# A change to a kernel

A Trainium2 kernel in raw Bass. Each change is traced through the code before it is run; then its result is given, and at the end why.

## The inputs

From the reference program:

~~~python
D_MODEL = 1024
BATCH = 1
SEQ = 256
DEPTH = 2
HEAD_DIM = 64
ATTN_Q_HEADS = D_MODEL // (2 * HEAD_DIM)
ATTN_KV_HEADS = max(1, ATTN_Q_HEADS // 4)
RET_HEADS = D_MODEL // (2 * HEAD_DIM)
ATTN_WIDTH = ATTN_Q_HEADS * HEAD_DIM
KV_WIDTH = ATTN_KV_HEADS * HEAD_DIM
RET_WIDTH = RET_HEADS * HEAD_DIM
MIX_WIDTH = ATTN_WIDTH + RET_WIDTH
IN_SPLITS = (ATTN_WIDTH,
             ATTN_WIDTH + KV_WIDTH,
             ATTN_WIDTH + 2 * KV_WIDTH,
             ATTN_WIDTH + 2 * KV_WIDTH + RET_WIDTH,
             ATTN_WIDTH + 2 * KV_WIDTH + 2 * RET_WIDTH,
             ATTN_WIDTH + 2 * KV_WIDTH + 3 * RET_WIDTH)
IN_WIDTH = ATTN_WIDTH + 2 * KV_WIDTH + 4 * RET_WIDTH
WINDOW = 128
ATTN_BLOCK = 128
RET_CHUNK = 128
ROPE_THETA = 10000.0
RET_THETA = 10000.0
D_FF = ((8 * D_MODEL // 3 + 127) // 128) * 128
LN_EPS = 1e-5
GN_EPS = 1e-6
DEEPNORM_ALPHA = (2 * DEPTH) ** 0.25
DEEPNORM_BETA = (8 * DEPTH) ** -0.25
A_HEADS = 6
A_NOPE = 64
A_ROPE = 32
A_V = 64
def setup_inputs(seed=0):
    out = dict(first_inputs(seed))
    for name, value in second_inputs(seed + 1).items():
        if name != "x":
            out[name + "_2"] = value
    return out
def setup_inputs(seed=0):
    import zlib
    import numpy as np
    out = dict(_drawn_inputs(seed))
    spreads = {}
    factors = {'attn_sinks': 8.0, 'b_ada_2': 5.918, 'q_norm_g_2': 8.0, 'kv_norm_g_2': 8.0}
    for name, (base, spread) in spreads.items():
        noise = np.random.default_rng([zlib.crc32(name.encode()), seed]).standard_normal(out[name].shape)
        drawn = base * np.exp(spread * noise) if base else spread * noise
        out[name] = __import__('jax').numpy.asarray(drawn.astype(out[name].dtype))
    for name, factor in factors.items():
        out[name] = (out[name] * factor).astype(out[name].dtype)
    return out
~~~

## The kernel

This version passes the check below. Parts that the changes do not touch are left out, as marked.

~~~python
import math
from contextlib import ExitStack
import numpy as np
import concourse.bass as bass
from concourse import mybir
F32 = mybir.dt.float32
F32R = mybir.dt.float32r
ALU = mybir.AluOpType
ACT = mybir.ActivationFunctionType
AX_X = mybir.AxisListType.X
P = 128
S = 256
TT = S // P
D = 1024
KT = D // P
HD = 64
DEPTH = 2
F = 2816
FU = 256
ROUNDS = F // FU
TAIL = 4
UNIT = KT * FU
HALF = 512
ALPHA = (2 * DEPTH) ** 0.25
LN_EPS = 1e-5
GN_EPS = 1e-6
RMS_EPS = 1e-6
NEG = -1e30
TAKEN = -3e38
TOPK = min(256, S // 4)
TOPK_PARTS = 4
A_TILE, B_TILE = 0, 1
ATTN1_HEADS, KV1_HEADS, RET_HEADS = 8, 2, 8
QA, KA, VA, QR, KR, VR, GR = 0, 512, 640, 768, 1280, 1792, 2304
IN1 = 2816
A_HEADS, A_NOPE, A_ROPE, B_HEADS, C_HEADS, IDX_HEADS = 6, 64, 32, 6, 4, 8
A_HD = A_NOPE + A_ROPE
CQ, CKV, KROPE, QB, KB, VB, QC, KC, VC, QI, KI, WI, GATE = (
    0, 768, 1024, 1056, 1440, 1824, 2208, 2464, 2720, 2976, 3488, 3552, 3560)
Q_LORA, KV_LORA = 768, 256
R_CQ, R_CKV = 0, 768
R_QA, R_VA = 0, 576
R_KI2, R_KI, R_WI, R_VB, R_KR = 1024, 1088, 1152, 1160, 1544
R_VC = 1576
R_ROW = 1832
C_QI, C_KI, C_QKB, C_QKC = 0, 4, 5, 11
C_TILES = 15
MOD = 3 * D
MOD_CHUNKS = 16
MOD_STEPS = MOD_CHUNKS // 2
MOD_W = MOD // MOD_CHUNKS
STAGES = [("ffn", 0, 1), ("mix1", 0, 2), ("ffn", 0, 3), ("ffn", 1, 1), ("mix1", 1, 2), ("ffn", 1, 3),
          ("mix2", 0, 0), ("mix2", 1, 0)]
FIRST2, LAST = 6, 7
KIND = [k for k, _, _ in STAGES]
LAYER = [l for _, l, _ in STAGES]
STEPS = {"W": [(0, (0, 1, 2, 3)), (1, (0, 1)), (1, (2, 3))],
# ... lines 58 to 60 left out
RET_STEPS = [(0, 0), (0, 1), (1, 1)]
IDX_STEPS = [(0, (0, 1, 2, 3)), (1, (0, 1)), (1, (2, 3))]
GROUP_HEADS = {"W": 8, "A": 6, "B": 6, "C": 4}
GROUP_COL = {"W": 0, "A": 0, "B": 384, "C": 768}
YPARTS = {"mix1": [(0, 1, 2, 3), (4, 5, 6, 7)], "mix2": [(0, 1, 2), (3, 4, 5), (6, 7)]}
BLOCKS = {"mix1": {"KV": ([("KV", 0)], 0, 256, (4, 4), (0, 256)),
# ... lines 67 to 79 left out
TURNED = {("QB", 0): (4, C_QKB, 2), ("QB", 1): (5, C_QKB + 2, 2), ("QB", 2): (4, C_QKB + 4, 2),
# ... lines 81 to 84 left out
    kind, l, n = STAGES[s]
# ... lines 86 to 112 left out
FIRST_UNITS, FIRST_KS = 2, 4
def xt(s, i):
    return [("xt", s, i, h) for h in range(2)]
def halves(s, name, kinds=("hi", "lo")):
    return [(kind, s, name, h) for h in range(2) for kind in kinds]
OPENING = {"ffn": [("gu", 0, 0), ("gu", 0, 1), ("gu", 1, 0)], "mix1": [("KV", 0), ("QA", 0), ("QA", 1)],
           "mix2": [("L0", 0), ("L0", 1), ("L1", 0)]}
def ffn_jobs(s):
    gu = lambda r, i: [("gu", s, r, i, h) for h in range(2)]
    down = lambda r, i: [("down", s, r, i)]
    if s == 0:
        first = lambda ks: [("first", s, p) for p in ks]
        jobs = [("xt", s, 0, 0), ("xt", s, 1, 0)] + first(range(4)) + gu(0, 0)[:1] + first((4, 5)) + [("xt", s, 0, 1)]
        jobs += gu(0, 1)[:1] + first((6, 7)) + [("xt", s, 1, 1)] + gu(0, 0)[1:] + gu(0, 1)[1:]
        jobs += gu(1, 0)[:1] + [("ht", s, 0)] + gu(1, 0)[1:] + [("params", s)] + gu(1, 1)
    else:
        jobs = gu(0, 0)[:1] + halves(s, ("gu", 1, 1)) + gu(0, 0)[1:] + gu(1, 0)[:1] + xt(s, 1) + halves(s, ("gu", 2, 0))
        jobs += gu(1, 0)[1:] + gu(0, 1) + [("params", s)]
        jobs += gu(1, 1)[:1] + [("ht", s, 0)] + gu(1, 1)[1:]
    lag = 0
    for r in range(2, ROUNDS):
        jobs += gu(r, 0) + [("ht", s, r - 1)]
        if r > 2:
            jobs += [("spread", s, r - 3), ("modrow", s, r - 3)]
        if r < 2 + MOD_STEPS:
            jobs += [("modsum", s, r - 2)]
        jobs += gu(r, 1)
        if lag < ROUNDS - TAIL:
            jobs += down(lag, 0) + down(lag, 1)
            lag += 1
        if r < 2 + MOD_STEPS:
            jobs += [("modsplit", s, r - 2)]
        if r == 4 and s == FIRST2 - 1:
            jobs += [("modload", FIRST2)]
        if r == 6 and s == FIRST2 - 1:
            jobs += [("fold", FIRST2)]
    if s == FIRST2 - 1:
        jobs += [("gains", FIRST2)]
    tail = list(range(ROUNDS - TAIL, ROUNDS))
    jobs += down(tail[0], 0) + down(tail[1], 0) + [("ht", s, ROUNDS - 1)] + down(tail[2], 0) + down(tail[3], 0)
    jobs += [("norm", s, 0)]
    for r in tail[:-1]:
        jobs += down(r, 1)
    return jobs + xt(s + 1, 0) + down(tail[-1], 1) + [("norm", s, 1)]
def row(s, name, i):
    return [("row", s, name, i, h) for h in range(len(BLOCKS[KIND[s]][name][0]))]
# ... lines 159 to 196 left out
def listed(order, s):
    def part(w):
        return tuple(part(v) for v in w.split("/")) if "/" in w else int(w) if w.isdigit() else w
    jobs = []
    for w in order.split():
        to = s + (w[0] == "+")
        if to < len(KIND):
            kind, *rest = w.lstrip("+").split(":")
            jobs.append((kind, to, *(part(v) for v in rest)))
    return jobs
def mix1_jobs(s):
    return listed(MIX1_ORDER, s)
def mix2_jobs(s):
    return listed(MIX2_ORDER, s) + ([("gains", s + 1)] if s < LAST else [])
JOBS = []
# ... lines 212 to 215 left out
    kind, s = job[:2]
# ... lines 217 to 227 left out
def last_pair(job):
    kind, s = job[:2]
    if s != LAST or kind not in ("down", "out") or job[3] != 1:
        return None
    count = ROUNDS if kind == "down" else 4
    return {count - 2: 0, count - 1: 1}.get(job[2])
def columns_of(job):
    kind, s = job[:2]
    ks, width, _ = unit_shape(*unit_of(job))
    if kind == "row":
        return ks * BLOCKS[KIND[s]][job[2]][2]
    return ks * width * (2 if kind == "T" else 1)
def uses(jobs):
    units, first, last, streamed = [], {}, {}, [0]
    for j, job in enumerate(jobs):
        got = unit_of(job)
# ... lines 244 to 253 left out
SLOTS = 5
SPLIT_BEHIND = 5 * 1024
SBUF_FIRST, SLOTS_AT, SBUF_END = 8320, 9216, 229368
IDLE_START, IDLE_FIRST = 8, 4
def with_splits(jobs):
    units, first, last, streamed = uses(jobs)
    placed, places, at = set(jobs), [[] for _ in jobs], 0
# ... lines 261 to 274 left out
JOBS = with_splits(JOBS)
UNITS, FIRST_USE, LAST_USE, _ = uses(JOBS)
NUMBER = {u: n for n, u in enumerate(UNITS)}
for kind_ in ("hi", "lo"):
    assert [q[1:] for q in JOBS if q[0] == kind_] == [(*u, h) for u in UNITS[FIRST_UNITS:] for h in range(2)], "split in order"
SLOT = [n % SLOTS for n in range(len(UNITS))]
AFTER = [n - SLOTS if n >= SLOTS else None for n in range(len(UNITS))]
NARROW = 72
def pieces_of(u, h):
    return [q for q, piece in enumerate(unit_shape(*u)[2]) if h == 0 or piece[4] > NARROW]
LANDINGS = []
for n_, u_ in enumerate(UNITS):
    before = [LANDINGS[m] for m in range(n_) if SLOT[m] == SLOT[n_]]
    LANDINGS.append([(before[-1][h_] if before else 0) + (16 * len(pieces_of(u_, h_)) if n_ >= FIRST_UNITS else 0)
                     for h_ in range(2)])
def gu_bank(s, r, i):
    return 4 + (r if s > 0 and r < 2 else i)
class Counts:
    def __init__(self):
        self.total, self.value = {}, {}
    def add(self, name, key, n=1):
        self.total[name] = self.total.get(name, 0) + n
        self.value[name, key] = self.total[name]
    def so_far(self, name):
        return self.total.get(name, 0)
COUNT = Counts()
TURN = {}
BANK_BEFORE = {}
SCORES_BEFORE = {}
STEP_BEFORE = {}
BUFFER, BUFFER_BEFORE = {}, {}
READ_BEFORE = {}
ENDS = {}
def turn_banks_of(job):
    kind, s = job[:2]
    return {"xt": ((job[-1] + (job[2] if s == 0 else 0)) % 2 if kind == "xt" else 0,), "ht": (0,), "spread": (1,), "tr": (0, 1), "turn": (0, 1),
            "trret": (job[-1] % 2,) if kind == "trret" else (), "trlat": (job[-1] % 2,) if kind == "trlat" else (),
            "trA": (job[-1] % 2,) if kind == "trA" else (), "trki": (1,),
            "ycols": ((job[2] + job[3]) % 2,) if kind == "ycols" and KIND[s] == "mix1" and job[3] == 1 else ()}.get(kind, ())
def count_jobs():
    held, step, readers, stage, buffers = {}, None, {}, 0, []
    turns = [0, 0]
    for j, job in enumerate(JOBS):
        kind, s = job[:2]
        TURN[job] = []
# ... lines 320 to 322 left out
        if kind in ("gu", "row", "T") and s != stage:
            held, step, readers, stage, buffers = {}, None, {}, s, []
        got = unit_of(job)
# ... lines 326 to 330 left out
            group = (s, job[2], tile) if kind in ("gu", "row") else (s, got[1], tile)
            if kind in ("gu", "row", "T"):
                bank = {"gu": lambda: gu_bank(s, job[2], tile),
                        "row": lambda: BLOCKS[KIND[s]][job[2]][3][tile], "T": lambda: TURNED[got[1]][0]}[kind]()
# ... lines 335 to 341 left out
                    elif not (kind == "row" and job[2] == "KV" and tile == 0):
# ... lines 343 to 350 left out
                    ENDS[group] = ("used", n + 1)
                else:
                    COUNT.add("group_done", group)
                    ENDS[group] = ("group_done", COUNT.value["group_done", group])
                if kind in ("down", "out"):
                    ENDS["sums", s, tile] = ENDS[group]
        if kind in ("xt", "ht", "trlat", "ycols"):
            COUNT.add("hi_part", job)
        if kind == "ycols" and not TURN[job]:
            COUNT.add("y_cols", job)
        if kind == "out":
            SCORES_BEFORE[job] = COUNT.so_far("scores")
            if job[2:] == (0, 0):
                for h in range(2):
                    BANK_BEFORE[s, "out", 0, h] = held[4 + h]
        if kind in ("idx", "score", "ret"):
# ... lines 367 to 369 left out
        if kind in ("idx", "score"):
# ... lines 371 to 403 left out
        if kind in ("gn", "latent"):
# ... lines 405 to 410 left out
        if kind in ("latent", "sq", "rope", "rot", "idx", "idxw", "ropeA", "ropeK", "modsum", "modsplit", "modrow"):
# ... lines 412 to 430 left out
at = COUNT.value
# ... lines 432 to 436 left out
    row, col = np.arange(P)[:, None], np.arange(2 * P)[None, :]
    back = row + P - col
# ... lines 439 to 442 left out
        at = T1_DECAY + (h % 2 * 4 + h // 2) * 256
        tab1[:, at:at + 256] = np.where(col >= row, np.exp((col - row) * log_gamma[h]), 0.0) * HD ** -0.5
    pos = np.arange(S, dtype=np.float64)[:, None]
    def rotation(freqs):
        ang = (pos.astype(np.float32) * freqs.astype(np.float32)[None, :]).astype(np.float64)
        both = np.concatenate([np.cos(ang), np.sin(ang)], axis=1)
        return both.reshape(TT, P, -1).transpose(1, 0, 2).reshape(P, -1)
# ... lines 450 to 456 left out
        at = T2_B + (h % 2 * 3 + h // 2) * 256
        tab2[:, at:at + 256] = np.where(times > 0, log_times - slopes[h] * back, NEG)
    for h in range(C_HEADS):
        at = T2_C + (h % 2 * 2 + h // 2) * 256
        tab2[:, at:at + 256] = np.where(back >= 0, -slopes[B_HEADS + h] * back, NEG)
    tab2[:, T2_ROPE:T2] = rotation(10000.0 ** (-np.arange(0, A_ROPE, 2) / A_ROPE))
    return tab1.astype(np.float32), tab2.astype(np.float32), np.eye(P, dtype=np.float32)
def head_of(group, pair, half):
    return pair + 4 * half if group == "W" else 2 * pair + half
class Steps:
    def __init__(self, eng, sem, marks):
        self.eng, self.sem, self.marks, self.n = eng, sem, marks, 0
    def wait(self, instruction):
        instruction.then_inc(self.sem, 1)
        self.n += 1
        self.eng.wait_ge(self.sem, self.n)
    def settle(self):
        self.eng.sem_inc(self.marks, 1)
    def count(self, instruction):
        instruction.then_inc(self.sem, 1)
        self.n += 1
        return self.n
def build(nc, t, out):
    with ExitStack() as ctx:
        place = [SBUF_FIRST]
        def sb(name, shape, dt=F32, offset=None):
            size = 4 * math.prod(shape[1:])
            if offset is None:
                offset = place[0]
                place[0] += size
                assert place[0] <= SBUF_END, (name, place[0])
            return nc.alloc_sbuf_tensor_at(name, shape, dt, offset=offset), offset
        def sem(name):
            return ctx.enter_context(nc.semaphore(name))
# ... lines 491 to 500 left out
        lat_hi, lat_at = sb("lat_hi", [P, KT, S], F32R)
        lat_lo, _ = sb("lat_lo", [P, KT, S], F32R)
        arena, _ = sb("arena", [P, 10880])
# ... lines 504 to 509 left out
        mod, mod_at = sb("mod", [P, MOD])
        small, _ = sb("small", [P, 62])
        prob_t = att[:, 2, :, :]
        h_rows = att[:, 0:2, :, :].rearrange("p t a b -> p t (a b)")
        silu_rows = arena[:, 0:512].rearrange("p (a n) -> p a n", a=2)
        hidden = arena[:, 512:1536].rearrange("p (r t n) -> p r t n", r=2, t=TT)
        rows1 = arena[:, 0:TT * IN1].rearrange("p (t n) -> p t n", t=TT)
        o = TT * IN1
        q1_t = arena[:, o:o + 1024].rearrange("p (j s) -> p j s", j=4)
        k1_t = arena[:, o + 1024:o + 1280]
        qr_t = arena[:, o + 1280:o + 2304].rearrange("p (j s) -> p j s", j=4)
        kr_t = arena[:, o + 2304:o + 3328].rearrange("p (j s) -> p j s", j=4)
        rot_tmp = arena[:, o + 3328:o + 3840]
# ... lines 523 to 543 left out
        mod_rows = nc.dram_tensor("mod_rows", (DEPTH, MOD), F32, kind="Internal").ap()
        gain_gate = mod[:, 2 * D:3 * D]
        def shift_scale(s):
            return arena[:, TT * R_ROW:TT * R_ROW + 2 * D] if s == FIRST2 else mod[:, 0:2 * D]
        room = [[few_first, 0], [small, 0]]
        def few(n):
            place_ = next(v for v in room if v[1] + n <= v[0].shape[1])
            place_[1] += n
            return place_[0][:, place_[1] - n:place_[1]]
# ... lines 553 to 573 left out
        ps = ctx.enter_context(nc.psum_tensor("ps", [P, 8, HALF], F32))
        landed = [[sem(f"w_landed{j}{h}") for h in range(2)] for j in range(SLOTS)]
        hi_ready, lo_ready, used = sem("w_hi_ready"), sem("w_lo_ready"), sem("w_used")
        turned, free = [sem("turned0"), sem("turned1")], [sem("free0"), sem("free1")]
        (group_done, silu_done, hidden_done, copied, hi_part, scores, score_free, maxed, probs, mixed, read_out,
         weighed, y_cols, ret_mixed, half_sum, var_ready, rstd_ready, h_ready, x_ready, y_ready, rope_done, rotated, idx_w_ready,
         idx_summed, rope_a_done, rope_k_done, squares, latent, folded, mod_summed, mod_hi, mod_lo, mod_row) = (
            sem(n) for n in ("group_done", "silu_done", "hidden_done", "copied", "hi_part", "scores", "score_free", "maxed",
                             "probs", "mixed", "read_out", "weighed", "y_cols", "ret_mixed", "half_sum", "var_ready", "rstd_ready",
                             "h_ready", "x_ready", "y_ready", "rope_done", "rotated", "idx_w_ready", "idx_summed",
                             "rope_a_done", "rope_k_done", "squares", "latent", "folded", "mod_summed", "mod_hi", "mod_lo", "mod_row"))
        x_in = [[sem(f"x_landed{i}{h}") for h in range(2)] for i in range(TT)]
        first_in = [sem(f"first_landed{k}") for k in range(FIRST_UNITS * FIRST_KS)]
        first_hi, first_lo = sem("first_hi_ready"), sem("first_lo_ready")
        tables_in, ident_in, c_in = sem("tables_landed"), sem("ident_landed"), sem("c_landed")
        params_in, sinks_in, gains_in, mod_in, gate_in, chunk_in, bias_in, mod_stored = (
            sem(n) for n in ("norm_params_landed", "sinks_landed", "latent_gains_landed", "shift_scale_landed",
# ... lines 591 to 594 left out
        ends = {"used": used, "group_done": group_done}
        def half_of(tile, n, h):
            ks, width, _ = unit_shape(*UNITS[n])
            whole = tile[:, 0:ks * width].rearrange("p (k n) -> p k n", k=ks)
            if UNITS[n][1][0] in ("down", "out"):
                return whole[:, :, h * HALF:(h + 1) * HALF]
            return whole[:, h * ks // 2:(h + 1) * ks // 2, :]
        def bank(b, n=HALF):
            return ps[:, b, 0:n]
        def by_pair(tile, t_, group, pairs):
            if group == "W":
                v = tile[:, t_, :].rearrange("p (f j) -> p f j", f=2)
            else:
                v = tile[:, t_, :].rearrange("p (j f) -> p f j", f=2)
            return v[:, :, pairs[0]:pairs[-1] + 1]
        def sink_of(pairs):
            return sinks.rearrange("p (f j) -> p f j", f=2)[:, :, pairs[0]:pairs[-1] + 1]
        def sum_banks(s, i):
            return {("ffn", 0): 0, ("ffn", 1): 2}.get((KIND[s], i), (4, 0)[i])
        block = ctx.enter_context(nc.Block())
        @block.sync
        def _(sp):
            def x_load(i, h):
                cols = slice(h * HALF, (h + 1) * HALF)
                sp.dma_start(x[:, i, cols], t["x"][0, i * P:(i + 1) * P, cols]).then_inc(x_in[i][h], 16)
            def first_load(p):
                n, k = divmod(p, FIRST_KS)
                dst = raw[n][:, k * HALF:(k + 1) * HALF].rearrange("p (a f) -> p a f", a=2)
                row = n * HALF + k * P
                src = t["ffn1_w_gu"][0, row:row + P, :].rearrange("p (a f) -> p a f", a=2)[:, :, 0:FU]
                sp.dma_start(dst, src).then_inc(first_in[p], 16)
            sp.dma_start(ident[:, :], t["ident"]).then_inc(ident_in, 16)
            x_load(0, 0)
# ... lines 628 to 636 left out
            for n, (s, name) in enumerate(UNITS):
# ... lines 638 to 641 left out
                if AFTER[n] is not None:
                    sp.wait_ge(used, AFTER[n] + 1)
                    sp.sem_inc(s_marks, 1)
                if AFTER[n] is None and n >= FIRST_UNITS + 2:
# ... lines 646 to 671 left out
        def _(pe):
            in_tile = set()
            def three(dst, a_hi, a_lo, b_hi, b_lo, start, stop):
                pe.matmul(dst, a_hi, b_hi, start=start, stop=False)
                pe.matmul(dst, a_hi, b_lo, start=False, stop=False)
                return pe.matmul(dst, a_lo, b_hi, start=False, stop=stop)
            def keep_warm(times, b):
                for _ in range(times):
                    pe.matmul(bank(b, P), ones[:, :].bitcast(F32), ones[:, :].bitcast(F32), start=True, stop=True)
            def parts_of(n):
                ks, width, _ = unit_shape(*UNITS[n])
                return [w[SLOT[n]][:, 0:ks * width].rearrange("p (k n) -> p k n", k=ks) for w in (w_hi, w_lo)]
            def unit_ready(n, j, h):
                if FIRST_USE[UNITS[n]] == j and n >= FIRST_UNITS:
                    pe.wait_ge(lo_ready, 2 * (n - FIRST_UNITS) + h + 1)
            def tile_ready(s, i, hf):
                if (s, i, hf) not in in_tile:
                    in_tile.add((s, i, hf))
                    b, n = TURN["xt", s, i, hf][0]
                    pe.wait_ge(free[b], n + 1)
            def bank_ready(group):
                if BANK_BEFORE[group] is not None:
                    name, value = BANK_BEFORE[group]
                    pe.wait_ge({"hidden": hidden_done, "copied": copied}[name], value)
            def signal_end(last, n, j, group):
                if LAST_USE[UNITS[n]] == j:
                    last.then_inc(used, 1)
                elif group in ENDS:
                    last.then_inc(group_done, 1)
            def rows_by(n, j, group, i, dst, a_hi, a_lo, kts, cols, start, stop):
                hi, lo = parts_of(n)
                tok = slice(i * P, (i + 1) * P)
# ... lines 704 to 709 left out
                        pe.wait_ge(first_lo, n * FIRST_KS + k + 1)
                    if a_hi is col_hi:
                        tile_ready(UNITS[n][0], i, kk // 4)
                    last = three(dst, a_hi[:, kk, tok], a_lo[:, kk, tok], hi[:, k, cols], lo[:, k, cols],
                                 start and k == 0, stop and k == len(kts) - 1)
                signal_end(last, n, j, group if stop else None)
            def wide(n, j, s, name, i, a_hi, a_lo, kts, start, stop, ready=lambda h: None):
                hi, lo = parts_of(n)
                if last_pair(JOBS[j]) is not None:
                    h = last_pair(JOBS[j])
                    cols = slice(h * HALF, (h + 1) * HALF)
                    for part in range(2):
                        m = n + part - h
                        hi, lo = parts_of(m)
                        for k in range(2):
                            kk = (kts[0] + 2 * (part - h)) % KT + k
                            last = three(bank(sum_banks(s, i) + h), a_hi[:, kk, i * P:(i + 1) * P], a_lo[:, kk, i * P:(i + 1) * P],
                                         hi[:, k, cols], lo[:, k, cols], False, part == 1 and k == 1)
                        if h == 1:
                            last.then_inc(used, 1)
                    if h == 0:
                        last.then_inc(half_sum, 1)
                    return
                for h in range(2):
                    ready(h)
                    if h == 1:
                        unit_ready(n, j, 1)
                    cols = slice(h * HALF, (h + 1) * HALF)
                    for k, kk in enumerate(kts):
                        last = three(bank(sum_banks(s, i) + h), a_hi[:, kk, i * P:(i + 1) * P], a_lo[:, kk, i * P:(i + 1) * P],
                                     hi[:, k, cols], lo[:, k, cols], start and k == 0, stop and k == 1)
                    if stop and h == 0:
                        last.then_inc(half_sum, 1)
                signal_end(last, n, j, (s, name, i))
            def turn(job, which, tiles):
                b, n = TURN[job][which]
                if n > 0:
                    pe.wait_ge(free[b], n)
                for src, c in tiles:
                    width = math.prod(src.shape[1:])
                    last = pe.transpose(ps[0:width, 6 + b, c:c + P], src, ident[:, :])
                last.then_inc(turned[b], 1)
            def turns_done(job):
                for b, n in TURN[job]:
                    pe.wait_ge(free[b], n + 1)
            def scores_free(job):
                if SCORES_BEFORE[job]:
                    pe.wait_ge(score_free, SCORES_BEFORE[job])
# ... lines 758 to 760 left out
            for j, job in enumerate(JOBS):
# ... lines 762 to 782 left out
                elif kind == "ht":
                    r = job[2]
                    pe.wait_ge(hidden_done, at["hidden", (s, r, 1)])
                    turn(job, 0, [(hidden[:, r % 2, i, f * P:(f + 1) * P], f * S + i * P) for f in range(2) for i in range(TT)])
                elif kind == "spread":
                    b, m = TURN[job][0]
                    pe.wait_ge(mod_lo, at["modsplit", ("modsplit", s, job[2])])
                    pe.wait_ge(free[b], m)
                    pe.matmul(ps[0:1, 7, 0:2 * MOD_W], ones[:, 0:1], ada_both[:, :], start=True, stop=True).then_inc(turned[b], 1)
                elif kind == "down":
                    r, i = job[2:]
                    turns_done(("ht", s, r))
                    q = 2 * (r % 4)
                    wide(n, j, s, ("down", r), i, lat_hi, lat_lo, (q, q + 1), r == 0, r == ROUNDS - 1)
                elif kind == "T":
                    name = got[1]
                    b, _, tiles = TURNED[name]
                    bank_ready((s, name, None))
                    hi, lo = parts_of(n)
                    for c in range(tiles):
                        for k in range(KT):
                            if c == 0 and k == KT // 2:
                                unit_ready(n, j, 1)
                            last = three(ps[:, b, c * S:(c + 1) * S], hi[:, k, c * P:(c + 1) * P], lo[:, k, c * P:(c + 1) * P],
                                         col_hi[:, k, :], col_lo[:, k, :], k == 0, k == KT - 1)
                    last.then_inc(used, 1)
                elif kind == "row":
                    name, i, h = job[2:]
# ... lines 811 to 831 left out
                elif kind == "trlat":
                    i, hf = job[2:]
                    pe.wait_ge(latent, at["latent", ("latent", s, i)])
                    turn(job, 0, [(rows2[:, i, (4 * hf + k) * P:(4 * hf + k + 1) * P], k * P) for k in range(4)])
                elif kind == "trki":
                    pe.wait_ge(copied, at["copied", (s, "VBX", 1)])
                    turn(job, 0, [(rows2[:, i, R_KI2:R_WI], i * P) for i in range(TT)])
                elif kind == "trA":
                    g = job[2]
                    if g < 3:
                        pe.wait_ge(rope_a_done, at["ropeA", ("ropeA", s, 1)])
                    else:
                        pe.wait_ge(rope_k_done, at["ropeK", ("ropeK", s, 1)])
# ... lines 845 to 962 left out
                elif kind == "out":
                    o_, i = job[2:]
                    needs = {2 * o_, 2 * o_ + 1} if last_pair(job) != 0 else {2 * o_, 2 * o_ + 1, 2 * o_ + 2, 2 * o_ + 3}
                    for part, tiles in enumerate(YPARTS[KIND[s]]):
                        if needs & set(tiles):
                            turns_done(("ycols", s, i, part))
                            if not TURN["ycols", s, i, part]:
                                pe.wait_ge(y_cols, at["y_cols", ("ycols", s, i, part)])
                    def ready(h):
                        if o_ == 0 and i == 0:
                            bank_ready((s, "out", 0, h))
                        if o_ == 0 and i == 1 and h == 0:
                            pe.wait_ge(score_free, SCORES_BEFORE[job])
                    wide(n, j, s, ("out", o_), i, lat_hi, lat_lo, (2 * o_, 2 * o_ + 1), o_ == 0, o_ == 3, ready)
        @block.scalar
        def _(act):
            def split(n, h):
                j = SLOT[n]
                if pieces_of(UNITS[n], h):
                    act.wait_ge(landed[j][h], LANDINGS[n][h])
                act.activation(half_of(w_hi[j], n, h), half_of(raw[j], n, h), ACT.Copy).then_inc(hi_ready, 1)
            def turn_wait(job, which=0):
                b, n = TURN[job][which]
                act.wait_ge(turned[b], n + 1)
                return b
            def turn_copy(job, dst, src_n, which=0, rows=P):
                b = turn_wait(job, which)
                act.activation(dst, ps[0:rows, 6 + b, 0:src_n], ACT.Copy).then_inc(free[b], 1)
            def group_end(group):
                name, value = ENDS[group]
                act.wait_ge(ends[name], value)
            def first_split(p):
                n, k = divmod(p, FIRST_KS)
                act.wait_ge(first_in[p], 16)
                piece = slice(k * HALF, (k + 1) * HALF)
                act.activation(w_hi[n][:, piece], raw[n][:, piece], ACT.Copy).then_inc(first_hi, 1)
            for j, job in enumerate(JOBS):
                kind, s = job[:2]
# ... lines 1001 to 1004 left out
                elif kind == "xt":
                    i, hf = job[2:]
                    b = turn_wait(job)
                    act.activation(col_hi[:, 4 * hf:4 * hf + 4, i * P:(i + 1) * P],
                                   bank(6 + b).rearrange("p (k s) -> p k s", k=4), ACT.Copy).then_inc(hi_part, 1)
                    if (s, i, hf) == (0, 1, 1):
                        act.wait_ge(c_in, 16)
                        act.activation(c_silu, c_raw, ACT.Silu).then_inc(c_ready, 1)
                elif kind == "gu" and job[4] == 1:
# ... lines 1014 to 1016 left out
                    if nth > 2:
                        act.wait_ge(hidden_done, nth - 2)
                    act.activation(silu_rows[:, nth % 2, :], ps[:, gu_bank(s, r, i), 0:FU], ACT.Silu)\
                        .then_inc(silu_done, 1)
                elif kind == "modsplit":
                    act.wait_ge(mod_summed, at["modsum", ("modsum", s, job[2])])
                    act.activation(ada_hi, ada_sum, ACT.Copy).then_inc(mod_hi, 1)
                elif kind == "ht":
                    q = 2 * (job[2] % 4)
                    b = turn_wait(job)
                    act.activation(lat_hi[:, q:q + 2, :].rearrange("p a b -> p (a b)"), bank(6 + b), ACT.Copy)\
                        .then_inc(hi_part, 1)
                elif kind == "T":
                    name = (job[2], job[3])
                    b, first, tiles = TURNED[name]
                    act.wait_ge(used, NUMBER[s, name] + 1)
                    dst, func = (gate_t, ACT.Silu) if name[0] == "G" else (cols2, ACT.Copy)
                    act.activation(dst[:, first:first + tiles, :],
                                   bank(b, tiles * S).rearrange("p (t n) -> p t n", t=tiles), func).then_inc(copied, 1)
                elif kind == "row" and job[4] == len(BLOCKS[KIND[s]][job[2]][0]) - 1:
                    name, i, _ = job[2:]
# ... lines 1038 to 1049 left out
                    else:
                        c = {"L0": 0, "L1": 512, "VBX": R_KI, "UQ0": R_QA, "UQ1": R_QA + 288, "UV": R_VA, "VC": R_VC}[name]
                        dst = rows2[:, i, c:c + width]
                        if name == "VBX":
                            act.activation(rows2[:, i, R_KI2:R_KI], src[:, 0:R_WI - R_KI], ACT.Copy)
                    act.activation(dst, src, ACT.Silu if name == "GR" else ACT.Copy).then_inc(copied, 1)
                elif kind == "tr":
                    i = job[2]
# ... lines 1058 to 1062 left out
                elif kind == "idx":
# ... lines 1064 to 1066 left out
                    if before[0] == "idx":
                        act.wait_ge(idx_summed, at["idx", before])
                    else:
                        for b, n in TURN[("turn",) + before[1:]]:
                            act.wait_ge(turned[b], n + 1)
                    prob = att[:, BUFFER[job], :, :]
                    n = len(pairs) * (i + 1) * P
                    for half in range(2):
                        act.wait_ge(scores, SCORES_BEFORE[job] + half + 1)
                        act.activation(prob[:, half, 0:n], bank(half, n), ACT.Relu).then_inc(score_free, 1)
                elif kind == "score":
                    group, m = job[2:]
# ... lines 1079 to 1145 left out
        def _(dve):
            steps = Steps(dve, v_steps, v_marks)
            tt, stt, ts = dve.tensor_tensor, dve.scalar_tensor_tensor, dve.tensor_scalar
            def split(n, h):
                j = SLOT[n]
                dve.wait_ge(hi_ready, 2 * (n - FIRST_UNITS) + h + 1)
                tt(half_of(w_lo[j], n, h), half_of(raw[j], n, h), half_of(w_hi[j], n, h).bitcast(F32), ALU.subtract)\
                    .then_inc(lo_ready, 1)
            def first_split(p):
                n, k = divmod(p, FIRST_KS)
                dve.wait_ge(first_hi, p + 1)
                piece = slice(k * HALF, (k + 1) * HALF)
                tt(w_lo[n][:, piece], raw[n][:, piece], w_hi[n][:, piece].bitcast(F32), ALU.subtract).then_inc(first_lo, 1)
            def lo_part(key, src, hi, lo, b):
                dve.wait_ge(hi_part, at["hi_part", key])
                tt(lo, src, hi.bitcast(F32), ALU.subtract).then_inc(free[b], 1)
            def norm(s, i):
# ... lines 1163 to 1185 left out
                if i == 0:
                    if folds:
                        dve.wait_ge(folded, at["fold", ("fold", s + 1)])
                    else:
                        dve.wait_ge(params_in, at["params_in", s])
# ... lines 1191 to 1205 left out
            def rope(x1, x2, whole, sin, shape, cos_whole, tmp1, tmp2):
                tt(tmp1, x2, sin.to_broadcast(shape), ALU.mult)
                steps.wait(tt(tmp2, x1, sin.to_broadcast(shape), ALU.mult))
                steps.wait(tt(whole, whole, cos_whole, ALU.mult))
                tt(x1, x1, tmp1, ALU.subtract)
                return tt(x2, x2, tmp2, ALU.add)
# ... lines 1212 to 1214 left out
            for j, job in enumerate(JOBS):
# ... lines 1216 to 1224 left out
                    lo_part(job, bank(6 + b).rearrange("p (k s) -> p k s", k=4), col_hi[:, tiles, toks],
                            col_lo[:, tiles, toks], b)
                elif kind == "gu" and job[4] == 1:
                    r, i, _ = job[2:]
                    nth = at["silu", (s, r, i)]
                    if r >= 2:
                        b, n = TURN["ht", s, r - 2][0]
                        dve.wait_ge(turned[b], n + 1)
                    dve.wait_ge(silu_done, nth)
                    stt(hidden[:, r % 2, i, :], silu_rows[:, nth % 2, :], 0.5, ps[:, gu_bank(s, r, i), FU:2 * FU],
                        ALU.mult, ALU.mult).then_inc(hidden_done, 1)
                elif kind == "ht":
                    q = 2 * (job[2] % 4)
                    b = TURN[job][0][0]
                    lo_part(job, bank(6 + b), lat_hi[:, q:q + 2, :].rearrange("p a b -> p (a b)"),
                            lat_lo[:, q:q + 2, :].rearrange("p a b -> p (a b)"), b)
                elif kind == "modsum":
                    if at["modsum", job] == 1:
# ... lines 1243 to 1245 left out
                    for k in range(1, KT):
                        last = stt(ada_sum, ada_w[:, k, :], c_silu[:, k:k + 1], ada_sum, ALU.mult, ALU.add)
                        if k < KT - 1:
                            steps.wait(last)
                    last.then_inc(mod_summed, 1)
                elif kind == "modsplit":
                    dve.wait_ge(mod_hi, at["modsplit", job])
                    tt(ada_lo, ada_sum, ada_hi.bitcast(F32), ALU.subtract).then_inc(mod_lo, 1)
                elif kind == "modrow":
                    b, n = TURN["spread", s, job[2]][0]
                    dve.wait_ge(bias_in, at["bias_in", ("modsum", s, job[2])])
                    dve.wait_ge(turned[b], n + 1)
                    steps.wait(tt(ada_row, ps[0:1, 7, 0:MOD_W], ada_bias, ALU.add))
                    tt(ada_row, ada_row, ps[0:1, 7, MOD_W:2 * MOD_W], ALU.add).then_inc(mod_row, 1)
                    dve.wait_ge(mod_row, at["modrow", job])
                    dve.sem_inc(free[b], 1)
                elif kind == "norm":
                    norm(s, job[2])
                elif kind == "xlate":
                    i = job[2]
                    if i == 0:
                        dve.wait_ge(params_in, at["params_in", s - 1])
                    steps.wait(stt(y[:, i, :], y[:, i, :], mean_var[:, i, 0:1], norm_g[:, :], ALU.subtract, ALU.mult))
                    stt(x[:, i, :], y[:, i, :], rstd[:, i:i + 1], norm_b[:, :], ALU.mult, ALU.add).then_inc(x_ready, 1)
                elif kind == "rope":
# ... lines 1271 to 1494 left out
            def chunk(s, c):
                l, first = LAYER[s], 0 if STAGES[s][2] == 1 else MOD_STEPS
                cols = slice((c + first) * MOD_W, (c + first + 1) * MOD_W)
                return l, cols
            def chunk_load(s, c):
                l, cols = chunk(s, c)
                steps.settle()
                pool.dma_start(ada_w, t["w_ada_2"][l, :, cols].rearrange("(k p) n -> p k n", p=P)).then_inc(chunk_in, 16)
            def bias_load(s, c):
                l, cols = chunk(s, c)
                pool.dma_start(ada_bias, t["b_ada_2"][l, cols].partition_broadcast(1)).then_inc(bias_in, 16)
# ... lines 1506 to 1568 left out
def kernel(**inputs):
# ... lines 1570 to 1575 left out
    t = {k[3:]: nc.dram_tensor(k, v.shape, mybir.dt.from_np(v.dtype), kind="ExternalInput").ap()
         for k, v in arrays.items()}
    out = nc.dram_tensor("out_0", (1, S, D), F32, kind="ExternalOutput").ap()
# ... lines 1579 to 1582 left out
~~~

## The check

Each version is built for the chip and then run in the instruction-level simulator with its race detector on. The run must end, and the outputs must be finite and agree with the reference within bounds. A version can fail by a data race, a semaphore race, a deadlock, NaN or inf, wrong values, a read of memory that it has not written, or a refusal by the build. The simulator fills memory that was never written with NaN and refuses most reads of bytes that still belong to an earlier tile. The race detector takes semaphore waits and drains, with what follows from them, as order. Queue order serves between TensorE's matmuls and transposes, except in the row-tile case below; on another engine it does not order a compute instruction's write after an earlier compute instruction's read, whatever the distance. It also counts as data races, when nothing orders them, two engines on one PSUM bank and 32-partition quadrant, reads included; two matmuls from different row tiles of one tiling mode into one bank and quadrant; and two Pool instructions in which different Q7 cores both read or both write the same 16 partitions, the cores being counted from each operand's start partition. A wait on an engine's compute instruction covers its earlier compute instructions. Most reads of SBUF or PSUM bytes last written under another tensor's name are refused, padding included.

## Change 1, to the kernel above

~~~diff
--- before.py
+++ after.py
@@ -120,26 +120,35 @@
 def ffn_jobs(s):
     gu = lambda r, i: [("gu", s, r, i, h) for h in range(2)]
     down = lambda r, i: [("down", s, r, i)]
+    blocks, moved, parts = (lambda r, kind=kind: [(kind, s, r)] for kind in ("hturn", "hmove", "hparts"))
     if s == 0:
         first = lambda ks: [("first", s, p) for p in ks]
         jobs = [("xt", s, 0, 0), ("xt", s, 1, 0)] + first(range(4)) + gu(0, 0)[:1] + first((4, 5)) + [("xt", s, 0, 1)]
         jobs += gu(0, 1)[:1] + first((6, 7)) + [("xt", s, 1, 1)] + gu(0, 0)[1:] + gu(0, 1)[1:]
-        jobs += gu(1, 0)[:1] + [("ht", s, 0)] + gu(1, 0)[1:] + [("params", s)] + gu(1, 1)
+        jobs += blocks(0) + gu(1, 0)[:1] + moved(0) + gu(1, 0)[1:] + parts(0) + [("params", s)] + gu(1, 1) + blocks(1)
     else:
         jobs = gu(0, 0)[:1] + halves(s, ("gu", 1, 1)) + gu(0, 0)[1:] + gu(1, 0)[:1] + xt(s, 1) + halves(s, ("gu", 2, 0))
-        jobs += gu(1, 0)[1:] + gu(0, 1) + [("params", s)]
-        jobs += gu(1, 1)[:1] + [("ht", s, 0)] + gu(1, 1)[1:]
+        jobs += gu(1, 0)[1:] + gu(0, 1) + blocks(0) + [("params", s)]
+        jobs += gu(1, 1)[:1] + moved(0) + gu(1, 1)[1:] + blocks(1) + parts(0)
     lag = 0
     for r in range(2, ROUNDS):
-        jobs += gu(r, 0) + [("ht", s, r - 1)]
+        if r == 2:
+            jobs += gu(r, 0)[:1] + moved(1) + gu(r, 0)[1:]
+        else:
+            jobs += gu(r, 0)
+        jobs += parts(r - 1)
         if r > 2:
             jobs += [("spread", s, r - 3), ("modrow", s, r - 3)]
         if r < 2 + MOD_STEPS:
             jobs += [("modsum", s, r - 2)]
         jobs += gu(r, 1)
+        if r < ROUNDS - 1:
+            jobs += blocks(r)
         if lag < ROUNDS - TAIL:
-            jobs += down(lag, 0) + down(lag, 1)
+            jobs += down(lag, 0) + moved(r) + down(lag, 1)
             lag += 1
+        elif r < ROUNDS - 1:
+            jobs += moved(r)
         if r < 2 + MOD_STEPS:
             jobs += [("modsplit", s, r - 2)]
         if r == 4 and s == FIRST2 - 1:
@@ -354,8 +363,12 @@
                     ENDS[group] = ("group_done", COUNT.value["group_done", group])
                 if kind in ("down", "out"):
                     ENDS["sums", s, tile] = ENDS[group]
-        if kind in ("xt", "ht", "trlat", "ycols"):
+        if kind in ("xt", "ht", "hparts", "trlat", "ycols"):
             COUNT.add("hi_part", job)
+        if kind in ("hturn", "hparts"):
+            COUNT.add(kind, job[1:])
+        if kind == "hmove":
+            COUNT.add(kind, job[1:], 4 * 16)
         if kind == "ycols" and not TURN[job]:
             COUNT.add("y_cols", job)
         if kind == "out":
@@ -513,6 +526,8 @@
         h_rows = att[:, 0:2, :, :].rearrange("p t a b -> p t (a b)")
         silu_rows = arena[:, 0:512].rearrange("p (a n) -> p a n", a=2)
         hidden = arena[:, 512:1536].rearrange("p (r t n) -> p r t n", r=2, t=TT)
+        h_blocks = arena[:, 1536:2048].rearrange("p (b n) -> p b n", b=4)
+        h_cols = arena[:, 2048:2560].rearrange("p (a n) -> p a n", a=4)
         rows1 = arena[:, 0:TT * IN1].rearrange("p (t n) -> p t n", t=TT)
         o = TT * IN1
         q1_t = arena[:, o:o + 1024].rearrange("p (j s) -> p j s", j=4)
@@ -577,11 +592,13 @@
         turned, free = [sem("turned0"), sem("turned1")], [sem("free0"), sem("free1")]
         (group_done, silu_done, hidden_done, copied, hi_part, scores, score_free, maxed, probs, mixed, read_out,
          weighed, y_cols, ret_mixed, half_sum, var_ready, rstd_ready, h_ready, x_ready, y_ready, rope_done, rotated, idx_w_ready,
-         idx_summed, rope_a_done, rope_k_done, squares, latent, folded, mod_summed, mod_hi, mod_lo, mod_row) = (
+         idx_summed, rope_a_done, rope_k_done, squares, latent, folded, mod_summed, mod_hi, mod_lo, mod_row,
+         h_turned, h_moved, h_split) = (
             sem(n) for n in ("group_done", "silu_done", "hidden_done", "copied", "hi_part", "scores", "score_free", "maxed",
                              "probs", "mixed", "read_out", "weighed", "y_cols", "ret_mixed", "half_sum", "var_ready", "rstd_ready",
                              "h_ready", "x_ready", "y_ready", "rope_done", "rotated", "idx_w_ready", "idx_summed",
-                             "rope_a_done", "rope_k_done", "squares", "latent", "folded", "mod_summed", "mod_hi", "mod_lo", "mod_row"))
+                             "rope_a_done", "rope_k_done", "squares", "latent", "folded", "mod_summed", "mod_hi", "mod_lo", "mod_row",
+                             "hidden_blocks_turned", "hidden_blocks_moved", "hidden_split"))
         x_in = [[sem(f"x_landed{i}{h}") for h in range(2)] for i in range(TT)]
         first_in = [sem(f"first_landed{k}") for k in range(FIRST_UNITS * FIRST_KS)]
         first_hi, first_lo = sem("first_hi_ready"), sem("first_lo_ready")
@@ -609,6 +626,13 @@
             return v[:, :, pairs[0]:pairs[-1] + 1]
         def sink_of(pairs):
             return sinks.rearrange("p (f j) -> p f j", f=2)[:, :, pairs[0]:pairs[-1] + 1]
+        def h_part(tile, q):
+            return tile[:, q:q + 2, :].rearrange("p g (a n) -> p g a n", a=4)
+        def h_tile(tile, k, i):
+            return tile[:, k, :].rearrange("p (a i t) -> p i a t", a=4, i=TT)[:, i, :, :]
+        def row_tile(tile, k, i):
+            return tile[:, k, i * P:(i + 1) * P]
+        h_as_columns = h_cols.rearrange("p a (g n) -> p g a n", g=2)
         def sum_banks(s, i):
             return {("ffn", 0): 0, ("ffn", 1): 2}.get((KIND[s], i), (4, 0)[i])
         block = ctx.enter_context(nc.Block())
@@ -713,7 +737,7 @@
                     last = three(dst, a_hi[:, kk, tok], a_lo[:, kk, tok], hi[:, k, cols], lo[:, k, cols],
                                  start and k == 0, stop and k == len(kts) - 1)
                 signal_end(last, n, j, group if stop else None)
-            def wide(n, j, s, name, i, a_hi, a_lo, kts, start, stop, ready=lambda h: None):
+            def wide(n, j, s, name, i, a_hi, a_lo, kts, start, stop, ready=lambda h: None, of=row_tile):
                 hi, lo = parts_of(n)
                 if last_pair(JOBS[j]) is not None:
                     h = last_pair(JOBS[j])
@@ -736,7 +760,7 @@
                         unit_ready(n, j, 1)
                     cols = slice(h * HALF, (h + 1) * HALF)
                     for k, kk in enumerate(kts):
-                        last = three(bank(sum_banks(s, i) + h), a_hi[:, kk, i * P:(i + 1) * P], a_lo[:, kk, i * P:(i + 1) * P],
+                        last = three(bank(sum_banks(s, i) + h), of(a_hi, kk, i), of(a_lo, kk, i),
                                      hi[:, k, cols], lo[:, k, cols], start and k == 0, stop and k == 1)
                     if stop and h == 0:
                         last.then_inc(half_sum, 1)
@@ -791,9 +815,13 @@
                     pe.matmul(ps[0:1, 7, 0:2 * MOD_W], ones[:, 0:1], ada_both[:, :], start=True, stop=True).then_inc(turned[b], 1)
                 elif kind == "down":
                     r, i = job[2:]
-                    turns_done(("ht", s, r))
+                    if r < ROUNDS - 1:
+                        pe.wait_ge(h_split, at["hparts", (s, r)])
+                    else:
+                        turns_done(("ht", s, r))
                     q = 2 * (r % 4)
-                    wide(n, j, s, ("down", r), i, lat_hi, lat_lo, (q, q + 1), r == 0, r == ROUNDS - 1)
+                    wide(n, j, s, ("down", r), i, lat_hi, lat_lo, (q, q + 1), r == 0, r == ROUNDS - 1,
+                         of=h_tile if r < ROUNDS - 1 else row_tile)
                 elif kind == "T":
                     name = got[1]
                     b, _, tiles = TURNED[name]
@@ -991,6 +1019,12 @@
             def group_end(group):
                 name, value = ENDS[group]
                 act.wait_ge(ends[name], value)
+            def h_move(q):
+                src = h_blocks[:, q, :]
+                row = src.ap[0][0]
+                act.dma_start(h_cols[32 * q:32 * q + 32, :, :],
+                              bass.AP(tensor=src.tensor, offset=src.offset, ap=[[row, 32], [32 * row, 4], [1, P]]))\
+                    .then_inc(h_moved, 16)
             def first_split(p):
                 n, k = divmod(p, FIRST_KS)
                 act.wait_ge(first_in[p], 16)
@@ -1026,6 +1060,20 @@
                     b = turn_wait(job)
                     act.activation(lat_hi[:, q:q + 2, :].rearrange("p a b -> p (a b)"), bank(6 + b), ACT.Copy)\
                         .then_inc(hi_part, 1)
+                elif kind == "hmove":
+                    r = job[2]
+                    act.wait_ge(h_turned, at["hturn", (s, r)])
+                    if at["hturn", (s, r)] > 1:
+                        act.wait_ge(h_split, at["hturn", (s, r)] - 1)
+                    for q in range(4):
+                        h_move(q)
+                elif kind == "hparts":
+                    r = job[2]
+                    q = 2 * (r % 4)
+                    act.wait_ge(h_moved, at["hmove", (s, r)])
+                    if r >= 4:
+                        act.wait_ge(used, NUMBER[s, ("down", r - 4)] + 1)
+                    act.activation(h_part(lat_hi, q), h_as_columns, ACT.Copy).then_inc(hi_part, 1)
                 elif kind == "T":
                     name = (job[2], job[3])
                     b, first, tiles = TURNED[name]
@@ -1228,11 +1276,21 @@
                     r, i, _ = job[2:]
                     nth = at["silu", (s, r, i)]
                     if r >= 2:
-                        b, n = TURN["ht", s, r - 2][0]
-                        dve.wait_ge(turned[b], n + 1)
+                        dve.wait_ge(h_turned, at["hturn", (s, r - 2)])
                     dve.wait_ge(silu_done, nth)
                     stt(hidden[:, r % 2, i, :], silu_rows[:, nth % 2, :], 0.5, ps[:, gu_bank(s, r, i), FU:2 * FU],
                         ALU.mult, ALU.mult).then_inc(hidden_done, 1)
+                elif kind == "hturn":
+                    r = job[2]
+                    dve.wait_ge(hidden_done, at["hidden", (s, r, 1)])
+                    if at["hturn", (s, r)] > 1:
+                        dve.wait_ge(h_moved, 4 * 16 * (at["hturn", (s, r)] - 1))
+                    dve.transpose(h_blocks.rearrange("p b (g i t) -> p b g i t", g=2, t=32),
+                                  hidden[:, r % 2, :, :].rearrange("p i (g b f) -> p b g i f", g=2, b=4)).then_inc(h_turned, 1)
+                elif kind == "hparts":
+                    q = 2 * (job[2] % 4)
+                    dve.wait_ge(hi_part, at["hi_part", job])
+                    tt(h_part(lat_lo, q), h_as_columns, h_part(lat_hi, q).bitcast(F32), ALU.subtract).then_inc(h_split, 1)
                 elif kind == "ht":
                     q = 2 * (job[2] % 4)
                     b = TURN[job][0][0]
~~~

### Trace

1. The hunks, in order.
 - `ffn_jobs`: `ht` for rounds 0..9 becomes `hturn`, `hmove` and `hparts`; `ht` stays for round 10.
 - `count_jobs`: `hparts` joins `hi_part`. The counts `hturn` and `hparts` rise by 1, `hmove` by 64.
 - Views: `h_blocks` is arena 1536:2048 and `h_cols` is arena 2048:2560.
 - Semaphores: `h_turned`, `h_moved`, `h_split`.
 - Helpers: `h_part`, `h_tile`, `row_tile`, `h_as_columns`; `wide` gains `of`.
 - PE: `down` waits on `h_split` for r < 10 and reads through `h_tile`.
 - ACT: `h_move` (four DMAs with a hand-built source pattern), `hmove`, `hparts`.
 - DVE: the `gu` wait moves to `h_turned`; `hturn` and `hparts` are added.

2. Job coverage. ROUNDS = 11, TAIL = 4. `blocks` runs for 0 and 1, then for r = 2..9. `moved(0)` and `moved(1)` are explicit. Loops r = 2..8 have lag 0..6 and emit `moved(r)` between the two downs; r = 9 takes the `elif`; r = 10 emits none. `parts(0)` is explicit, and loops 2..10 emit parts 1..9. Each kind appears ten times per stage, in round order. `down` for 0..9 has its `h_split`, and round 10 keeps `ht`.

3. Layout. `hidden` is [token, r, i, feature], with feature = g·128 + b·32 + f. A 32x32 transpose gives h_blocks[32a+f, b, (g,i,t)] = hidden of token 128i+32a+t. Free sizes are 4·2·2·32 = 512 on both sides. The move intends h_cols[32q+f, a, n] = h_blocks[32a+f, q, n]. `h_part` then stores column a·64 + i·32 + t in tile q+g, and `h_tile` picks [a, t] for one i, so M = 4·32 = 128 in token order. The intended arithmetic is right. The transpose input has four free dims (steps 32, 128, 256, 1). The Trainium skill's SBUF page describes a 4-D operand plus a channel count, which does not exclude it.

4. Can the move counts be met by the wrong DMAs? Move n waits for `h_turned` n and, for n > 1, `h_split` n-1. ACT `hparts` n waits for 64n, and it precedes move n+1 on ACT. For n = 1, 2 and 60 the thresholds are 64, 128 and 3840; each is the sum of all increments issued so far. DVE `hturn` n waits for 64(n-1), and move n cannot start before that transpose. Only full sums are waited for, so no partial DMA count is trusted.

5. Can `h_blocks` or `h_cols` be overwritten too early? `h_blocks` is rewritten only after `h_moved` 64(n-1), which covers the DMA reads. `h_cols` is rewritten after `h_split` n-1; that DVE subtract had waited for `hi_part`, so both readers are finished.

6. `hidden`: round 2 writes slot 0 after `h_turned` for round 0, and round 9 writes slot 1 after round 7's. Round 10 waits for round 8. `hturn` waits for `hidden_done` of tile 1 before reading. Across stages, norm's `steps.wait` and the next silu chain come after the last transpose; waiting for a later DVE instruction covers it.

7. `lat_hi`: slot q = 2·(r%4). Rounds 0..3 follow `h_turned`, hence silu of this stage, hence PE work after the previous stage's last matmul. For round 4, ACT waits for `used` at `("down", 0)`, which was issued in loop 2, while parts(4) is in loop 5. Round 9 needs down(5), issued in loop 7. The DVE write of `lat_lo` follows `hi_part`, so it inherits this order.

8. A removed wait: PE's `ht` formerly made ACT and DVE wait on `turned`. Does `modsplit` in loop r now overwrite `ada_hi` under `spread` r-3? DVE `modrow` waits for that spread's `turned` value, then `modsum` runs, and ACT waits on `mod_summed`. That chain remains.

9. Deadlock in the opening of a later stage. DVE: turn 0, gu(1,1), turn 1, parts 0. ACT: move 0, silu(1,1), parts 0, move 1. Turn 1 needs move 0, which is already ahead on ACT; parts 0 on DVE needs ACT parts 0, which needs only move 0. Move 1 needs `h_split` 1 and turn 1. No cycle. In stage 0, parts 0 precedes turn 1 and is simpler.

10. Arena ownership: the new views keep arena's name. Old rows1 data at 1536:2560 has been consumed before x exists for this stage's gu. The placement of `ada_w` and its neighbours is in left-out lines, so overlap with 1536:2560 cannot be tested.

11. The DMA operand. `src = h_blocks[:, q, :]` is a view of arena, so `row = src.ap[0][0]` is 10880 elements. The source pattern is `[[row, 32], [32 * row, 4], [1, P]]`: dim 0 takes 32 partitions, and dim 1 steps 32·10880 = 348160 elements, meant as 32 partitions. Is that a legal SBUF side of a DMA? The Trainium skill's DMA page says that a non-leading dim stepping whole partitions mis-addresses on trn2: the partition comes from dim 0 only and later steps run inside that partition's row. The exemption it gives is for a destination walked through a shape register; this is a plain source.

12. Size of the error for q = 0: a = 0 reads partitions 0..31 correctly. a = 1 asks for 348160·4 = 1392640 bytes further along the same partition, against a 262144-byte partition stride and 229376 active bytes. The operand cannot express "32 partitions on" on this chip. Its destination, `h_cols[32 * q:32 * q + 32, :, :]`, has 32 partitions in dim 0 and is proper, so only the source breaks the rule.

13. How does it surface? The page reports that such a pattern can build and then mis-address, with the vendor compiler rejecting only the plain transposed form. Whether this builder refuses it, or the simulator reads it flat, out of bounds or wrongly, is not decided by a printed line. A flat reading would give step 3's intended data and a pass. A strict reading fails at the first `hmove` of stage 0, at build time if operand rules are enforced there.

14. Weighing. Ordering, counts, slots and layout all close. The one definite fault is the partition step in dim 1 of the `h_move` source, present in all 240 moves. As an operand the hardware rules do not allow, it is most likely to be met first as a build refusal; out of bounds or wrong values come behind that. A pass remains possible if the pattern is taken by flat indexing. The forecast is a refusal.

Verdict before the run: the build refuses it (chance of passing: 36 in 100).

### Result

The version was refused by the build.

~~~text
AssertionError: matmul: the stationary operand (lhsT) lowers to [[2048, 128], [64, 4], [1, 32]], which must be a [K, M] pattern with exactly one free dimension (got 3 dims including the partition dim); slice or rearrange lhsT so its free dims merge (the compiler back end: "RHS AP can only have one free dimension")
  line 695, in build: @block.tensor
  line 823, in _: wide(n, j, s, ("down", r), i, lat_hi, lat_lo, (q, q + 1), r == 0, r == ROUNDS - 1,
  line 763, in wide: last = three(bank(sum_banks(s, i) + h), of(a_hi, kk, i), of(a_lo, kk, i),
  line 699, in three: pe.matmul(dst, a_hi, b_hi, start=start, stop=False)
~~~

## Trying a fix

The build refuses `a_hi` in `three`, reached from `down`: line 823 passes `of=h_tile`. One row of `lat_hi` is KT·S = 2048 elements. `h_part` stores column a·64 + i·32 + t, so `h_tile` for one i yields [64, 4] and [1, 32], which do not merge; lhsT needs one free dimension. The repair must store each i as 128 adjacent columns: i·128 + a·32 + t. `hparts` can do this because g and i merge on both sides: lat steps 128, 32, 1 and `h_cols` steps 32, 128, 1, three free dims. `row_tile` then serves. The other inexpressible operand, the `h_move` source of steps 11 and 12, becomes sixteen copies with partitions in dim 0 only, and both counts become 16 * 16.

~~~diff
--- before.py
+++ after.py
@@ -369,5 +369,5 @@
             COUNT.add(kind, job[1:])
         if kind == "hmove":
-            COUNT.add(kind, job[1:], 4 * 16)
+            COUNT.add(kind, job[1:], 16 * 16)
         if kind == "ycols" and not TURN[job]:
             COUNT.add("y_cols", job)
@@ -628,10 +628,8 @@
             return sinks.rearrange("p (f j) -> p f j", f=2)[:, :, pairs[0]:pairs[-1] + 1]
         def h_part(tile, q):
-            return tile[:, q:q + 2, :].rearrange("p g (a n) -> p g a n", a=4)
-        def h_tile(tile, k, i):
-            return tile[:, k, :].rearrange("p (a i t) -> p i a t", a=4, i=TT)[:, i, :, :]
+            return tile[:, q:q + 2, :].rearrange("p g n -> p (g n)").rearrange("p (m a t) -> p m a t", m=4, a=4)
         def row_tile(tile, k, i):
             return tile[:, k, i * P:(i + 1) * P]
-        h_as_columns = h_cols.rearrange("p a (g n) -> p g a n", g=2)
+        h_as_columns = h_cols.rearrange("p a (m t) -> p m a t", m=4)
         def sum_banks(s, i):
             return {("ffn", 0): 0, ("ffn", 1): 2}.get((KIND[s], i), (4, 0)[i])
@@ -821,6 +819,5 @@
                         turns_done(("ht", s, r))
                     q = 2 * (r % 4)
-                    wide(n, j, s, ("down", r), i, lat_hi, lat_lo, (q, q + 1), r == 0, r == ROUNDS - 1,
-                         of=h_tile if r < ROUNDS - 1 else row_tile)
+                    wide(n, j, s, ("down", r), i, lat_hi, lat_lo, (q, q + 1), r == 0, r == ROUNDS - 1)
                 elif kind == "T":
                     name = got[1]
@@ -1021,9 +1018,6 @@
                 act.wait_ge(ends[name], value)
             def h_move(q):
-                src = h_blocks[:, q, :]
-                row = src.ap[0][0]
-                act.dma_start(h_cols[32 * q:32 * q + 32, :, :],
-                              bass.AP(tensor=src.tensor, offset=src.offset, ap=[[row, 32], [32 * row, 4], [1, P]]))\
-                    .then_inc(h_moved, 16)
+                for a in range(4):
+                    act.dma_start(h_cols[32 * q:32 * q + 32, a, :], h_blocks[32 * a:32 * a + 32, q, :]).then_inc(h_moved, 16)
             def first_split(p):
                 n, k = divmod(p, FIRST_KS)
@@ -1285,5 +1279,5 @@
                     dve.wait_ge(hidden_done, at["hidden", (s, r, 1)])
                     if at["hturn", (s, r)] > 1:
-                        dve.wait_ge(h_moved, 4 * 16 * (at["hturn", (s, r)] - 1))
+                        dve.wait_ge(h_moved, 16 * 16 * (at["hturn", (s, r)] - 1))
                     dve.transpose(h_blocks.rearrange("p b (g i t) -> p b g i t", g=2, t=32),
                                   hidden[:, r % 2, :, :].rearrange("p i (g b f) -> p b g i f", g=2, b=4)).then_inc(h_turned, 1)
~~~

Every stationary operand becomes 128 adjacent columns, in the token order that `ht` gives. The subtract keeps three free dims. Four ffn stages of ten moves raise `h_moved` to 10240, and each wait still asks for a full sum. Two risks remain: the DVE transpose input has four free dims, which the refusal may have hidden, and 1536:2560 of `arena` may likely overlap something placed in left-out lines. Chance of passing: 66 in 100.

The patched version was refused by the build.

~~~text
DOES NOT COMPILE: (StreamTranspose: I-11623)Source Kernel "kernel:"File "kernel.py",line 1282 [INTERNAL_ERROR] [NCC_IXCG824] StreamTranspose src pattern num_elem must be 1
 6# 0x000055FA7768959B in bin/walrus_driver
[cut]
~~~

### A second try, on top of the first

The first fault is gone: the build passes the matmuls and now refuses an operand that it hid. `StreamTranspose` at line 1282 is `dve.transpose` in `hturn`. Its source, `p i (g b f) -> p b g i f`, has four free dims: steps 32, 128, 256 and 1, counts 4, 2, 2 and 32. None merge: b (32) lies outside g (128), g outside i (256), and i steps 256 over a run of 32. The message wants a count of 1, likely in the outermost. The repair must hand over few dims. Storing `hidden` as (g, i, n) makes a round one run of 512, transposed into another. The copies then gather block q from step 128 with three dims a side, and `h_cols` keeps its g, i, t order for `hparts`. The only other printed users, the `gu` write and the `ht` read, follow the view.

~~~diff
--- before.py
+++ after.py
@@ -526,6 +526,8 @@
         h_rows = att[:, 0:2, :, :].rearrange("p t a b -> p t (a b)")
         silu_rows = arena[:, 0:512].rearrange("p (a n) -> p a n", a=2)
-        hidden = arena[:, 512:1536].rearrange("p (r t n) -> p r t n", r=2, t=TT)
-        h_blocks = arena[:, 1536:2048].rearrange("p (b n) -> p b n", b=4)
+        hidden_runs = arena[:, 512:1536].rearrange("p (r n) -> p r n", r=2)
+        hidden = arena[:, 512:1536].rearrange("p (r f t n) -> p r t f n", r=2, f=2, t=TT)
+        h_turned_run = arena[:, 1536:2048]
+        h_blocks = h_turned_run.rearrange("p (m b t) -> p m b t", m=4, b=4)
         h_cols = arena[:, 2048:2560].rearrange("p (a n) -> p a n", a=4)
         rows1 = arena[:, 0:TT * IN1].rearrange("p (t n) -> p t n", t=TT)
@@ -806,5 +808,5 @@
                     r = job[2]
                     pe.wait_ge(hidden_done, at["hidden", (s, r, 1)])
-                    turn(job, 0, [(hidden[:, r % 2, i, f * P:(f + 1) * P], f * S + i * P) for f in range(2) for i in range(TT)])
+                    turn(job, 0, [(hidden[:, r % 2, i, f, :], f * S + i * P) for f in range(2) for i in range(TT)])
                 elif kind == "spread":
                     b, m = TURN[job][0]
@@ -1019,5 +1021,6 @@
             def h_move(q):
                 for a in range(4):
-                    act.dma_start(h_cols[32 * q:32 * q + 32, a, :], h_blocks[32 * a:32 * a + 32, q, :]).then_inc(h_moved, 16)
+                    act.dma_start(h_cols[32 * q:32 * q + 32, a, :].rearrange("p (m t) -> p m t", m=4),
+                                  h_blocks[32 * a:32 * a + 32, :, q, :]).then_inc(h_moved, 16)
             def first_split(p):
                 n, k = divmod(p, FIRST_KS)
@@ -1273,5 +1276,6 @@
                         dve.wait_ge(h_turned, at["hturn", (s, r - 2)])
                     dve.wait_ge(silu_done, nth)
-                    stt(hidden[:, r % 2, i, :], silu_rows[:, nth % 2, :], 0.5, ps[:, gu_bank(s, r, i), FU:2 * FU],
+                    stt(hidden[:, r % 2, i, :, :], silu_rows[:, nth % 2, :].rearrange("p (f n) -> p f n", f=2), 0.5,
+                        ps[:, gu_bank(s, r, i), FU:2 * FU].rearrange("p (f n) -> p f n", f=2),
                         ALU.mult, ALU.mult).then_inc(hidden_done, 1)
                 elif kind == "hturn":
@@ -1280,6 +1284,5 @@
                     if at["hturn", (s, r)] > 1:
                         dve.wait_ge(h_moved, 16 * 16 * (at["hturn", (s, r)] - 1))
-                    dve.transpose(h_blocks.rearrange("p b (g i t) -> p b g i t", g=2, t=32),
-                                  hidden[:, r % 2, :, :].rearrange("p i (g b f) -> p b g i f", g=2, b=4)).then_inc(h_turned, 1)
+                    dve.transpose(h_turned_run, hidden_runs[:, r % 2, :]).then_inc(h_turned, 1)
                 elif kind == "hparts":
                     q = 2 * (job[2] % 4)
~~~

Both transpose operands become a single run of 512 elements, so no outer count is above 1. Block (m, q) of source rows 32a onward lands at rows 32q onward, place (a, m), as `hparts` reads it. Bytes, waits and counts are unchanged. The version now likely reaches the simulator, where an overlap of `arena` 1536:2560 with tiles in left-out lines, or a race there, could still show. Chance of passing: 69 in 100.

The patched version passed the check.

The run confirms that the patch cures both refusals; the patched version was not run on a chip. "must store each i as 128 adjacent columns" is too strong: one constant step over 128 columns is also one free dim. The change's scheme stays, but each move now issues sixteen DMAs instead of four. No run tested the `h_move` hunk alone, so it is not proven that the check needed it. The fault guessed at in left-out `arena` lines did not show.

## Why change 1 failed

By the build's own rule, the stationary operand of a matmul without a DoubleRow `perf_mode` has exactly one free dimension after merging. Before the change `ht` protected it: the PE transposes wrote each token tile at `f * S + i * P`, so `down` read `i * P:(i + 1) * P` as one run. The second run adds a rule of the code generator: it refused a transpose source with four free dims that do not merge, and accepts one run of 512. Which dim its count refers to was not tested.

On a chip. The build refuses this version, so no program exists and nothing reaches a chip.

The trace in hindsight. The forecast of a refusal was right, but by a wrong cause: steps 11 to 14 blame the `h_move` source. Step 14's "The one definite fault is the partition step in dim 1" is false, since the runs show two others. Its "Ordering, counts, slots and layout all close" is false for layout, and so are step 13's "and a pass" and step 14's "A pass remains possible": both operands are refused however the DMA source is read. Step 3 found "M = 4·32 = 128" and tested only the token order, not the operand's form. It also counted the four free dims of the transpose input, and took a general 4-D operand as leave for this instruction, which the build does not give.

"all 240 moves" is false: four ffn stages of ten rounds give 40 moves, which is 160 DMAs. Step 4's case of n = 60 therefore does not occur; its argument holds for n up to 40.

Neither message names the `h_move` source. The Trainium skill's DMA page lists its form as mis-addressing, and the patched version no longer has it, so what the check makes of it stays open.

To carry over. When a change reorders the columns of a tile that feeds a matmul, write out the [step, count] pairs of the stationary slice and check that its free dims merge into one, as well as checking that it has the right elements in the right order. Do the same for each new transpose operand: a dim count that one instruction takes is no proof for another.
